# A change to a kernel

A Trainium2 kernel in raw Bass. Each change is traced through the code before it is run; then its result is given, and at the end why.

## The inputs

From the reference program:

~~~python
D_MODEL = 1024
BATCH = 1
SEQ = 512
DEPTH = 1
D_CONV = D_MODEL // 2
CONV_WIDTH = 31
M_INNER = D_MODEL // 2
M_HEADS = 4
M_HEAD_DIM = M_INNER // M_HEADS
QK_CONV_WIDTH = 4
CHUNK = 64
N_GROUPS = 4
E_PER_GROUP = 8
N_EXPERTS = N_GROUPS * E_PER_GROUP
TOP_K = 2
D_EXPERT = D_MODEL // 2
EXPERT_ROWS = 128
RMS_EPS = 1e-6
LN_EPS = 1e-5
IN_WIDTHS = (D_CONV, D_CONV, M_INNER, M_INNER, M_INNER, M_INNER, M_HEADS, M_HEADS, D_MODEL, D_MODEL)
D_IN = 2 * D_CONV + 4 * M_INNER + 2 * M_HEADS + 2 * D_MODEL
DEPTH_2 = 2
N_A_LAYERS = DEPTH_2 // 2
N_B_LAYERS = DEPTH_2 - N_A_LAYERS
A_HEADS = 8
A_DK = 128
A_DV = 128
A_CONV = 4
A_CHUNK = 64
A_QK = A_HEADS * A_DK
A_V = A_HEADS * A_DV
A_IN = 2 * A_QK + 2 * A_V + 2 * A_HEADS
B_HEADS = 16
B_KV_HEADS = 4
B_GROUP = B_HEADS // B_KV_HEADS
B_DH = 64
B_WINDOW = 128
B_BLOCK = 128
FFN_DIM = 2816
FFN_CONV = 3
EPS = 1e-6
_drawn_inputs = setup_inputs
def setup_inputs(seed=0):
    out = dict(first_inputs(seed))
    for name, value in second_inputs(seed + 1).items():
        if name != "x":
            out[name + "_2"] = value
    return out
def setup_inputs(seed=0):
    import zlib
    import numpy as np
    out = dict(_drawn_inputs(seed))
    spreads = {}
    factors = {'g_norm1': 6.671,
     'conv_dw_b': 5.256,
     'conv_ln_g': 8.0,
     'conv_ln_b': 6.669,
     'qk_conv_b': 7.338,
     'm_norm_g': 8.0,
     'g_norm2': 3.239,
     'b_rg': 8.0,
     'b_re': 8.0,
     'kv_norm_2': 3.631,
     'kv_b_2': 3.668,
     'b_norm_2': 6.147,
     'b_b_q_2': 8.0,
     'b_b_o_2': 9.834,
     'f_conv_b_2': 2.992,
     'b_sinks_2': 7.7}
    for name, (base, spread) in spreads.items():
        noise = np.random.default_rng([zlib.crc32(name.encode()), seed]).standard_normal(out[name].shape)
        drawn = base * np.exp(spread * noise) if base else spread * noise
        out[name] = __import__('jax').numpy.asarray(drawn.astype(out[name].dtype))
    for name, factor in factors.items():
        out[name] = (out[name] * factor).astype(out[name].dtype)
    return out
~~~

## The kernel

This version passes the check below. Parts that the changes do not touch are left out, as marked.

~~~python
from contextlib import ExitStack
import numpy as np
import concourse.bass as bass
from concourse import mybir
ALU = mybir.AluOpType
ACT = mybir.ActivationFunctionType
AX = mybir.AxisListType.X
F32 = mybir.dt.float32
F32R = mybir.dt.float32r
I32 = mybir.dt.int32
P = 128
D = 1024
# ... lines 13 to 55 left out
CONSTS = [("ident", P), ("ones", P), ("after", P), ("tri_strict", P), ("tri_incl", P),
# ... lines 57 to 105 left out
def build(nc, xt_in, wada, wall, wexp, w_if, w_router, w_ab, vecs, rows, b_if, cst_in, ints, att_bias, out_t):
# ... lines 107 to 110 left out
    with ctx:
        def sb(name, shape, dt=F32):
            return ctx.enter_context(nc.sbuf_tensor(name, shape, dt))
# ... lines 114 to 118 left out
        PS = ctx.enter_context(nc.psum_tensor("PS", [P, 8, 512], F32))
# ... lines 120 to 154 left out
        ident, ones = C("ident"), C("ones")
# ... lines 156 to 164 left out
        both = sb("both", [P, NG + E])
# ... lines 166 to 185 left out
        rs = [carve(NT) for _ in range(14)]
        r4 = [carve(NT, NG) for _ in range(3)]
        r8 = [carve(NT, EPG) for _ in range(5)]
        asg = [carve(NT, E) for _ in range(6)]
        onehot = [carve(NT, PAIR_ROWS) for _ in range(FIXED)]
        key = [carve(NT, 2) for _ in range(FIXED)]
# ... lines 192 to 194 left out
        er = [carve(E) for _ in range(10)]
# ... lines 196 to 199 left out
        posi = sb("posi", [P, 2, NT], I32)
# ... lines 201 to 327 left out
        def _(sp):
# ... lines 329 to 406 left out
                downs(before)
                rwait(sp, S("m_pc"), done + m_done(-1, 1))
                gates(1, second)
                rwait(sp, S("m_pc"), done + m_done(-1, 3))
                up_second(first[1])
                rwait(sp, S("m_pc"), done + m_done(-1, 5))
                downs(first)
                up_first(1, second[0])
            with sp.Fori(AHEAD, n) as d:
                done = 2 * PRODUCTS * d
                before, first, second = experts(2 * d - 1), experts(2 * d), experts(2 * d + 1)
                rwait(sp, S("m_pc"), done + m_done(-2, 3))
                up_second(before[1])
                rwait(sp, S("m_pc"), done + m_done(-2, 5))
                downs(before)
                gates(0, first)
                up_first(0, first[0])
                rwait(sp, S("m_pc"), done + m_done(-1, 3))
                up_second(first[1])
                rwait(sp, S("m_pc"), done + m_done(-1, 5))
                downs(first)
                gates(1, second)
                up_first(1, second[0])
            last = experts(2 * m + 1)
            rwait(sp, S("m_pc"), 2 * PRODUCTS * m + m_done(0, 3))
            up_second(last[1])
            rwait(sp, S("m_pc"), 2 * PRODUCTS * m + m_done(0, 5))
            downs(last)
            rwait(sp, S("m_sg"), 8 * n)
            for q in range(2):
                rwait(sp, S(f"xg{q}"), rows_in_at(None, n))
            sp.dma_start(wab[:], w_ab).then_inc(S("small2"), 16)
            for u in range(NU1, NU1 + 2):
                sp.dma_start(ring[:, u % 2], wall[u]).then_inc(S(f"unit{u % 2}"), 16)
            rwait(sp, S("sc0"), 32 * n + 16 * NT)
            sp.wait_ge(S("sc1"), 16 * (RESTS + NT))
            rwait(sp, S("m_pc"), 2 * PRODUCTS * n)
            for t in range(NT):
                sp.dma_start(A[:, 4 * t:4 * t + 4, :], y_asg.rearrange("(t p c) d -> t p (c d)", p=P, c=2)[t]).then_inc(S(f"to_A{t}"), 16)
            def load(u):
                if UNITS[u] in ("a_in7", "a_out0"):
                    sp.wait_ge(S("mm"), UNIT_USED[UNITS[u - 1]])
                    slot = 0
                else:
                    sp.wait_ge(S("mm"), UNIT_USED[UNITS[u - 2]])
                    slot = u % 2
                sp.dma_start(ring[:, slot], wall[u]).then_inc(S(f"unit{u % 2}"), 16)
            def load_up(layer):
                u0 = UIDX[f"up{layer}_0"]
                load(u0)
                load(u0 + 1)
                with sp.Fori(0, (FU - 3) // 2) as i:
                    for j in range(2):
                        sp.wait_ge(S("mm"), 8 * i + UNIT_USED[UNITS[u0 + j]])
                        sp.dma_start(ring[:, (u0 + j) % 2], wall[bass.ds(2 * i + u0 + 2 + j, 1)].rearrange("a p k n -> p (a k) n")).then_inc(S(f"unit{(u0 + j) % 2}"), 16)
                load(u0 + FU - 1)
            for u in range(NU1 + 2, UIDX["up0_0"]):
                if u == UIDX["a_out1"]:
                    sp.wait_ge(S("d_sm"), 2 * (NT - 1))
                load(u)
            load_up(0)
            for u in range(UIDX["down0_0"], UIDX["w_q1"] + 1):
                load(u)
            sp.wait_ge(S("xt"), 40)
            sp.dma_start(A[:, 12:20, :], att_bias.rearrange("p a b -> p (a b)").rearrange("p (a b) -> p a b", b=512)).then_inc(S("bias"), 16)
            for u in range(UIDX["w_q1"] + 1, UIDX["up1_0"]):
                load(u)
            load_up(1)
            for u in range(UIDX["down1_0"], NU):
                load(u)
            for q in range(NT):
                sp.wait_ge(S("h"), KD + q + 1)
                sp.dma_start(out_t[q], out_rows[:, q]).then_inc(S("out"), 16)
            sp.wait_ge(S("out"), 16 * NT)
# ... lines 481 to 486 stand in the diff
                freed(pe, g - 2)
                w = ring[:, unit_slot(name)]
                for j in range(4):
                    for k in range(k_tiles):
                        last = mm(PS[:, 4 * (g % 2) + j, :], w[:, k0 + k, j * P:(j + 1) * P], rhs(k), start=k == 0, stop=k == k_tiles - 1)
                    last.then_inc(S("mm"), 1)
            def wait_h(n):
                pe.wait_ge(S("h"), KD * (n + 1))
            def norm(n, bank):
                for k in range(KD):
                    pe.wait_ge(S("sq"), sq_count(n) + k + 1)
                    mm(PS[:, bank, :], ones, sq[:, k % 2, :], start=k == 0, stop=k == KD - 1).then_inc(S("sq_used"), 1)
            def norm_quarters(n):
                for k in range(KD):
                    g = QUARTER * (k % 4)
                    pe.wait_ge(S("sq"), sq_count(n) + k + 1)
                    last = mm(PS[g:g + QUARTER, NORM_BANK[n], :], ones[:, 0:QUARTER], A[:, k, :], start=k < 4, stop=k >= 4)
                last.then_inc(S("sq_used"), 1)
            def norm_total(n):
                pe.wait_ge(S("sq"), sq_count(n + 1))
                mm(PS[:, NORM_BANK[n], :], ones, sq[:, 0, :], start=True, stop=True).then_inc(S("sq_used"), 1)
            pe.wait_ge(S("small"), 32)
            norm(0, 0)
            def ada_rows(a):
                pe.wait_ge(S(ada_sem(a)), 16 * (1 if a < 4 else a // 2))
                w = ada_place(a)
                if 2 <= a < 6:
                    pe.wait_ge(S("ada_ev"), a - 1)
                for k in range(KD):
                    g = QUARTER * (k % 4)
                    last = mm(PS[g:g + QUARTER, ada_bank(a), :], sil_rows[:, k, :], w[:, k, :], start=k < 4, stop=k >= 4)
                last.then_inc(S("ada_row"), 1)
            def ada_cols(a, bank):
                if a < 6:
                    pe.wait_ge(S("ada_ev"), a + 1)
                else:
                    pe.wait_ge(S("ada_used"), a - 5)
                for j in range(4):
                    last = mm(PS[:, bank, 4 * a + j:4 * a + j + 1], ada_sums(a)[:, j * P:(j + 1) * P], ones[:, 0:1], start=True, stop=True)
                last.then_inc(S("ada_sum"), 1)
# ... lines 527 to 533 stand in the diff
                return mm(out, w[1], x_[0], start=False, stop=last_)
            def wait_split(n):
                pe.wait_ge(S("h_lo"), KD * (n + 1 + (MIX_SETS if n else 0)))
            for k in range(KD):
                pe.wait_ge(S("h_lo"), k + 1)
                last = product(PS[0:64, 4, :], (wif_hi[:, k, :], wif_lo[:, k, :]), (x_r[:, k, :], h_r[:, k, :]), k == 0, k == KD - 1)
            last.then_inc(S("if_mm"), 1)
            ada_rows(4)
            def v_rows():
                pe.wait_ge(S("ev_act"), 36)
                for t in range(NT):
                    for hd in range(MH):
                        last = nc.tensor.transpose(PS[:, t, hd * P:(hd + 1) * P], A[:, 16 + hd, t * P:(t + 1) * P], ident)
                last.then_inc(S("gT_mm"), 1)
            def conv_mean():
                pe.wait_ge(S("ev_act"), 38)
                pe.wait_ge(S("cv"), CT)
                for i in range(CT):
                    last = mm(PS[:, 0, :], ones, A[:, 40 + i, :], start=i == 0, stop=i == CT - 1)
                last.then_inc(S("cl_mm"), 1)
            def conv_var():
                for i in range(CT):
                    pe.wait_ge(S("cl_sq"), i + 1)
                    last = mm(PS[:, 3, :], ones, A[:, 4 + i, :], start=i == 0, stop=i == CT - 1)
                last.then_inc(S("cl_mm"), 1)
            def gate_columns():
                pe.wait_ge(S("g_rows"), 1)
                for t in range(NT):
                    last = nc.tensor.transpose(PS[:, 2, 256 + 4 * t:260 + 4 * t], gr[5][:, t * P:(t + 1) * P], ident[0:4, 0:4])
                last.then_inc(S("gT_mm"), 1)
            for g in range(10):
                if g == 1:
                    pe.wait_ge(S("if_ev"), 2)
                freed(pe, g - 2)
                for j in range(4):
                    p = 4 * g + j
                    if (g, j) in MOD_AT:
                        pe.wait_ge(S("mod_ev"), 2 + MOD_AT.index((g, j)))
                    pe.wait_ge(S("w_lo"), p + 1)
                    for k in range(KD):
                        last = product(PS[:, 4 * (g % 2) + j, :], (in_hi(p)[:, k, :], ring_r[:, g % 2, k, j * P:(j + 1) * P]),
                                       (x_r[:, k, :], h_r[:, k, :]), k == 0, k == KD - 1)
                    last.then_inc(S("mm"), 1)
                    if j < 2 and g in (0, 2, 4, 8):
                        n = (0, 2, 4, 8).index(g)
                        ada_cols(4 + 2 * n + j, MOD_BANK[n])
                    if p == 0:
                        ada_rows(5)
                    if p == 36:
                        v_rows()
                    if p == 37:
                        conv_mean()
                        gate_columns()
                    if p == 38:
                        conv_var()
            pe.wait_ge(S("g_rows"), 2)
            pe.wait_ge(S("em"), 3)
            pe.wait_ge(S("gT_ev"), 1)
            def head_maxima(hd):
                mm(PS[:, 4, :], max_of[:, hd * P:(hd + 1) * P], max_rows, start=True, stop=True).then_inc(S("ml_s"), 1)
            def head_scores(hd):
                pe.wait_ge(S("qk"), 2 * hd + 2)
                for s in range(NT):
                    mm(score_place(s), A[:, 48 + hd, s * P:(s + 1) * P], A[:, 44 + hd, s * P:T], start=True, stop=True).then_inc(S("ml_s"), 1)
            pe.wait_ge(S("ev_act"), 39)
            head_maxima(0)
            head_scores(0)
            pe.wait_ge(S("ev_act"), 41)
            for hd in range(MH):
                if hd == 1:
                    pe.wait_ge(S("cl_ev"), 1)
                if hd >= 2:
                    pe.wait_ge(S("ml_ad"), hd - 1)
                for s in range(NT):
                    pe.wait_ge(S("ml_p"), NT * hd + s + 1)
# ... lines 609 to 621 left out
                    mm(PS[:, 4 + hd, :], inverse_of[:, hd * P:(hd + 1) * P], inverse_hi, start=True, stop=False)
                    mm(PS[:, 4 + hd, :], inverse_of[:, hd * P:(hd + 1) * P], inverse_lo, start=False, stop=True).then_inc(S("ml_n"), 1)
            def head_means():
                for hd in range(MH):
                    pe.wait_ge(S("ml_h"), 1 + hd + 1)
                    mm(PS[:, 4 + hd, :], ones, A[:, 8 + hd, :], start=True, stop=True).then_inc(S("ml_mu"), 1)
            def head_vars():
                for hd in range(MH):
                    pe.wait_ge(S("ml_sq"), hd + 1)
                    mm(PS[:, 4 + hd, :], ones, A[:, 12 + hd, :], start=True, stop=True).then_inc(S("ml_var"), 1)
            def out_tile_of(q, u_hi, u_lo):
                slot, ks, cols = out_piece(q)
                pe.wait_ge(S("w_lo"), PIECES_IN + q + 1)
                w_lo = ring_r[:, slot, ks, cols]
                for k in range(CT):
                    last = product(PS[:, mix_bank(q), :], (out_hi(q)[:, k, :], w_lo[:, k, :]), (u_hi(k), u_lo(k)), k == 0, k == CT - 1)
                last.then_inc(S("mm"), 1)
            pe.wait_ge(S("h_lo"), KD + CT)
            for q in range(8):
                if q == 2:
                    inverse_rows()
                    head_means()
                if q == 3:
                    head_vars()
                if q >= 4:
                    pe.wait_ge(S("ev_dve"), q - 3)
                out_tile_of(q, lambda k: h_r[:, k, :], lambda k: h_hi_r[:, 2 + k, :])
            pe.wait_ge(S("ml_std"), MH)
            pe.wait_ge(S("h_lo"), 2 * KD)
            for q in range(8, 16):
                if q >= 12:
                    pe.wait_ge(S("ev_dve"), q - 7)
                out_tile_of(q, lambda k: hid_r[:, 16 + k, :], lambda k: hid_r[:, 8 + k, :])
            def router_logits(ks):
                for k in ks:
                    pe.wait_ge(S("xt"), k + 1)
                    last = mm(PS[HALF * (k % 2):HALF * (k % 2 + 1), 4, :], wg[:, k, :], x[:, k, :], start=k < 2, stop=k >= KD - 2)
                return last
            def square_sums(ks):
                for k in ks:
                    g = QUARTER * (k % 4)
                    pe.wait_ge(S("sq"), sq_count(1) + k + 1)
                    last = mm(PS[g:g + QUARTER, 5, :], ones[:, 0:QUARTER], x2[k], start=k < 4, stop=k >= 4)
                return last
            for p in range(KD):
                if p == KD - 1:
                    pe.wait_ge(S("wg"), 5)
                    pe.wait_ge(S("xt"), KD - 2)
                    mm(PS[:, 7, 0:NG + E], ones, wshift[:, 0, 0:NG + E], start=True, stop=True).then_inc(S("logits"), 1)
                    router_logits(range(KD - 2))
                    square_sums(range(4))
                pe.wait_ge(S("ev_dve"), p + 9)
                pe.wait_ge(S("w_lo"), PIECES_IN + 16 + p + 1)
                for k in range(KD):
                    if p == 0:
                        pe.wait_ge(S("h_lo"), 2 * KD + k + 1)
                    last = product(PS[:, mix_bank(16 + p), :], (in_hi(p)[:, k, :], ring_r[:, unit_slot(f"w_out{p // 4}"), k, (p % 4) * P:(p % 4 + 1) * P]),
                                   (merged_hi(k), a_r(24 + k)[:, 0, :]), k == 0, k == KD - 1)
                last.then_inc(S("mm"), 1)
            router_logits(range(KD - 2, KD)).then_inc(S("logits"), 1)
            square_sums(range(4, KD)).then_inc(S("logits"), 1)
            pe.wait_ge(S("eps"), 8)
            pe.wait_ge(S("rexp"), 1)
            for t in range(NT):
                last = mm(PS[:, 6, 64 * t:64 * t + NG + E], lgT[:, t * P:(t + 1) * P], both[:], start=True, stop=True)
            last.then_inc(S("logits"), 1)
            pe.wait_ge(S("rg"), 1)
            for t in range(NT):
                last = mm(PS[:, 7, 64 + t:65 + t], sums_q[:, t * P:(t + 1) * P], ones[:, 0:1], start=True, stop=True)
            last.then_inc(S("logits"), 1)
            def tokens_T(t):
                if t >= 2:
                    pe.wait_ge(S("ht_ev"), t - 1)
                for k in range(KD):
                    last = nc.tensor.transpose(PS[:, 2 * (t % 2) + k // 4, (k % 4) * P:(k % 4 + 1) * P], x[:, k, t * P:(t + 1) * P], ident)
# ... lines 697 to 706 stand in the diff
                    for lo, n, e, bank in ((0, HALF, 0, 5), (HALF, HALF, 1, 5), (P, QUARTER, 0, 4)):
                        v = 4 * (NT * f + t) + 2 * e
                        last = mm(PS[lo % P:lo % P + n, bank + 2 * f, 0:2], onehot[f][:, t, lo:lo + n], C("mine")[:, v:v + 2], start=t == 0, stop=t == NT - 1)
                last.then_inc(S("rank"), 1)
            pe.wait_ge(S("ht_ev"), NT)
            def rows_T(q, count, rest):
                pe.wait_ge(S(f"xg{q}"), count)
                for k in range(KD):
                    last = nc.tensor.transpose(PS[:, k // 4, (k % 4) * P:(k % 4 + 1) * P], xg[q][0][:, k // 4, (k % 4) * P:(k % 4 + 1) * P], ident)
                last.then_inc(S("m_tr"), 1 if rest else 2)
                if not rest:
                    return
                for k in range(KD):
                    last = nc.tensor.transpose(PS[:, 2, k * QUARTER:(k + 1) * QUARTER], xg[q][1][:, k // 4, (k % 4) * P:(k % 4 + 1) * P], ident[QUARTER * q:QUARTER * (q + 1), QUARTER * q:QUARTER * (q + 1)])
                last.then_inc(S("m_tr"), 1)
            def main_of(bank, w, steps):
                for k in range(KD):
                    for j in range(2):
                        last = mm(PS[HALF * j:HALF * (j + 1), bank, :], x_main[:, k // 4, (k % 4) * P + HALF * j:(k % 4) * P + HALF * (j + 1)],
                                  w[j][:, k, :], start=k == 0, stop=k == KD - 1)
                last.then_inc(S("m_pc"), steps)
            def rest_of(w):
                for k in range(KD):
                    for half in range(2):
                        g = HALF * (k % 2) + QUARTER * half
                        last = mm(PS[g:g + QUARTER, 5, 0:256], x_rest[:, k * QUARTER:(k + 1) * QUARTER], w[0][:, k, 256 * half:256 * (half + 1)],
                                  start=k < 2, stop=k >= KD - 2)
                last.then_inc(S("m_pc"), 1)
            def gate_and_up(d, q, rest):
                steps = 1 if rest else 2
                pe.wait_ge(S(f"wg{q}"), 32 * d + 32)
                pe.wait_ge(S("m_x"), 4 * d + (2 * q + 1))
                main_of(3, moe_gate[q], steps)
                if rest:
                    pe.wait_ge(S("m_x"), 4 * d + (2 * q + 2))
                    pe.wait_ge(S("m_y1"), 2 * d + (q + 1))
                    rest_of(moe_gate[q])
                pe.wait_ge(S(f"wu0{q}"), 16 * d + 16)
                pe.wait_ge(S("wu1"), 32 * d + 16 * (q + 1))
                main_of(4, moe_up[q], steps)
                if rest:
                    pe.wait_ge(S("m_h"), 8 * d + (4 * q + 1))
                    rest_of(moe_up[q])
                pe.wait_ge(S("m_h"), 8 * d + (4 * q + 2))
                for k in range(4):
                    last = nc.tensor.transpose(PS[:, 3, k * P:(k + 1) * P], hid_main[:, k * P:(k + 1) * P], ident)
                last.then_inc(S("m_tr"), 1 if rest else 2)
            def rest_T(d, q):
                pe.wait_ge(S("m_h"), 8 * d + (4 * q + 4))
                for k in range(2):
                    last = nc.tensor.transpose(PS[:, 4, k * HALF:(k + 1) * HALF], hid_rest[:, k * P:(k + 1) * P], ident[0:HALF, 0:HALF])
                last.then_inc(S("m_tr"), 1)
            def down(d, q, rest):
                pe.wait_ge(S("m_ht"), 2 * d + (q + 1))
                pe.wait_ge(S("m_y0"), 2 * d + (q + 1))
                for j in range(2):
                    pe.wait_ge(S(f"wd{j}"), 32 * d + 16 * (q + 1))
                for half in range(2):
                    for k in range(4):
                        for j in range(2):
                            last = mm(PS[HALF * j:HALF * (j + 1), 6 + half, :], hT_main[:, k * P + HALF * j:k * P + HALF * (j + 1)],
                                      moe_dn[j][:, 4 * half + k, :], start=k == 0, stop=k == 3)
                last.then_inc(S("m_pc"), 1 if rest else 2)
                if not rest:
                    return
                pe.wait_ge(S("m_hr"), 2 * d + (q + 1))
                for k in range(4):
                    at = HALF * (k % 2) + QUARTER * (k // 2)
                    for t in range(4):
# ... lines 776 to 782 stand in the diff
                rows_T(1 - q, rows_in_at(p + 1), p + 1 < RESTS)
                rest_T(d, q)
                down(d, q, True)
            n = doubles(pe)
            with pe.Fori(RESTS // 2, n) as d:
                for q in range(2):
# ... lines 789 to 794 stand in the diff
                    last = nc.tensor.transpose(PS[:, k, t * P:(t + 1) * P], A[:, 16 + 2 * t + k // 4, (k % 4) * P:(k % 4 + 1) * P], ident)
                    if t == NT - 1:
                        last.then_inc(S("yT"), 1)
            def w_split(slot, k, cols):
                return w_hi_r[:, k, cols], ring_r[:, slot, k, cols]
            def h_split(k):
                return h_hi_r[:, k, :], h_r[:, k, :]
            def hb_split(k):
                return hb_hi_r[:, k, :], top_r[:, k, :]
            def sgroup(g, rhs, frees=False, sums=None, emptied=None):
                name = GROUPS[g][0][0]
                freed(pe, g - 2)
                for j in range(4):
                    pe.wait_ge(S("w_lo"), split_count(UIDX[name], j))
                    if g == G_WQ and j == 3:
                        pe.wait_ge(S("rT"), 1)
                    if emptied is not None:
                        pe.wait_ge(S("l_ev"), emptied + j + 1)
                    for k in range(KD):
                        last = product(PS[:, 4 * (g % 2) + j, :], w_split(unit_slot(name), k, slice(j * P, (j + 1) * P)), rhs(k), k == 0, k == KD - 1)
                        if frees and j == 3 and k < KD - 1:
                            last.then_inc(S("h_free"), 1)
                    last.then_inc(S("mm"), 1)
                    if sums is not None:
                        pe.wait_ge(S("ev_dve"), EMPTIED[g - 1][1] - 4 + j + 1)
                        pe.wait_ge(S("l_sq"), sums + j + 1)
                        mm(PS[:, 4 * ((g + 1) % 2) + j, :], ones, sq[:, (sums + j) % 2, :], start=True, stop=True).then_inc(S("l_mm"), 1)
            def first_tile(g, split, n):
                name = GROUPS[g][0][0]
                freed(pe, g - 2)
                pe.wait_ge(S("w_lo"), split_count(UIDX[name], 0))
                for k in range(KD):
                    pe.wait_ge(S("h_lo"), KD * (split + MIX_SETS) + k + 1)
                    last = product(PS[:, 4 * (g % 2), :], w_split(unit_slot(name), k, slice(0, P)), h_split(k), k == 0, k == KD - 1)
                last.then_inc(S("mm"), 1)
                freed(pe, g - 1)
                norm_quarters(n)
                other_tiles(g, range(1, 2))
                norm_total(n)
            def some_tiles(g, rhs, tiles):
                name = GROUPS[g][0][0]
                for j in tiles:
                    pe.wait_ge(S("w_lo"), split_count(UIDX[name], j))
                    if g == G_WQ and j == 3:
                        pe.wait_ge(S("rT"), 1)
                    for k in range(KD):
                        last = product(PS[:, 4 * (g % 2) + j, :], w_split(unit_slot(name), k, slice(j * P, (j + 1) * P)), rhs(k), k == 0, k == KD - 1)
                    last.then_inc(S("mm"), 1)
            def other_tiles(g, tiles):
                name = GROUPS[g][0][0]
                for j in tiles:
                    pe.wait_ge(S("w_lo"), split_count(UIDX[name], j))
                    for k in range(KD):
                        last = product(PS[:, 4 * (g % 2) + j, :], w_split(unit_slot(name), k, slice(j * P, (j + 1) * P)), h_split(k), k == 0, k == KD - 1)
                    last.then_inc(S("mm"), 1)
            def a_tile(m, ks=range(KD)):
                pe.wait_ge(S("w_lo"), split_count(NU1 + m // 4, m % 4))
                for k in ks:
                    last = product(PS[:, m, :], w_split(unit_slot(UNITS[NU1 + m // 4]), k, slice((m % 4) * P, (m % 4 + 1) * P)), h_split(k), k == 0, k == KD - 1)
                if ks[-1] == KD - 1:
                    last.then_inc(S("mm"), 1)
            FIRST_KS, LAST_KS = range(KD // 2), range(KD // 2, KD)
            for k in range(KD):
                if k == 5:
                    norm_quarters(2)
                if k == 6:
                    norm_total(2)
                pe.wait_ge(S("h_lo"), KD * (1 + MIX_SETS) + k + 1)
                for m in range(min(k + 1, 4)):
                    if k == m:
                        pe.wait_ge(S("w_lo"), split_count(NU1, m))
                    for kk in range(0 if k == m else k, k + 1):
                        last = product(PS[:, m, :], w_split(unit_slot(UNITS[NU1]), kk, slice(m * P, (m + 1) * P)), h_split(kk), kk == 0, kk == KD - 1)
                    if k == KD - 1:
                        last.then_inc(S("mm"), 1)
# ... lines 870 to 873 left out
            gate_rows(FIRST_KS)
            norm_quarters(3)
            gate_rows(LAST_KS[:1])
            norm_total(3)
            gate_rows(LAST_KS[1:]).then_inc(S("ab_mm"), 1)
            pe.wait_ge(S("ab_ev"), 1)
            a_tile(4)
            pe.wait_ge(S("ab_ev"), 2)
            for t in range(NT):
                last = nc.tensor.transpose(PS[:, 7, 16 * t:16 * t + 16], ab_rows[:, t * P:(t + 1) * P], ident[0:2 * DH, 0:2 * DH])
            last.then_inc(S("ab_mm"), 1)
            a_tile(5)
            pe.wait_ge(S("std"), 4)
            a_tile(6)
            pe.wait_ge(S("ab_ev"), 3)
            a_tile(7)
            for g in range(2, 7):
                sgroup(G_AIN + g, h_split, sums=4 * (g - 2) if g < 6 else None, emptied=4 * (g - 3) if 3 <= g < 7 else None)
            freed(pe, G_AIN + 5)
            pe.wait_ge(S("l_ev"), 16)
            pe.wait_ge(S("g"), 1)
            for c in range(NT):
                last = mm(PS[:, 7, 8 * c:8 * c + 8], C("tri_incl"), dl[1][:, c, :], start=True, stop=True)
            last.then_inc(S("gc_mm"), 1)
            pe.wait_ge(S("a_silu"), 24)
            for t in range(NT):
                if t == 1:
                    pe.wait_ge(S("gc"), 1)
                if t >= 2:
                    pe.wait_ge(S("vt"), t - 1)
                for hd in range(DH):
                    last = nc.tensor.transpose(PS[:, 4 + 2 * (t % 2) + hd // 4, (hd % 4) * P:(hd % 4 + 1) * P], A[:, 46 + hd, t * P:(t + 1) * P], ident)
                last.then_inc(S("vk_mm"), 1)
            def heads(bank, lhs, rhs, sets=(0, 1)):
                for hd in range(4 * sets[0], 4 * sets[-1] + 4):
                    last = mm(PS[:, bank + hd // 4, (hd % 4) * P:(hd % 4 + 1) * P], lhs(hd), rhs(hd), start=True, stop=True)
                return last
            def row_sums(c):
                heads(6 * ((c + 1) % 2), lambda hd: dl[1][:, c, hd:hd + 1].broadcast_to([P, P]), lambda hd: C("tri_incl")).then_inc(S("d_gc"), 1)
            freed(pe, G_AIN + 6)
            pe.wait_ge(S("l_n"), 16)
            for t in range(NT):
                if t == 2:
                    pe.wait_ge(S("vt"), NT)
                    row_sums(0)
                if t >= 2:
                    pe.wait_ge(S("kt"), t - 1)
                for hd in range(DH):
                    last = nc.tensor.transpose(PS[:, 2 * (t % 2) + hd // 4, (hd % 4) * P:(hd % 4 + 1) * P], A[:, 8 + hd, t * P:(t + 1) * P], ident)
                last.then_inc(S("vk_mm"), 1)
            pe.wait_ge(S("kt"), NT - 1)
            row_sums(1)
            pe.wait_ge(S("kt"), NT)
            for c in range(NT):
                cols = slice(c * P, (c + 1) * P)
                if c + 2 < NT:
                    pe.wait_ge(S("d_arg"), c + 1)
                    row_sums(c + 2)
                if c:
                    pe.wait_ge(S("d_ua"), 2 * c - 1)
                heads(2, lambda hd: A[:, 8 + hd, cols], lambda hd: A[:, 8 + hd, cols]).then_inc(S("d_kk"), 1)
                if c:
                    pe.wait_ge(S("d_ua"), 2 * c)
                heads(4, lambda hd: A[:, 8 + hd, cols], lambda hd: A[:, hd, cols]).then_inc(S("d_kk"), 1)
            pe.wait_ge(S("wg"), 7)
            pe.wait_ge(S("d_arg"), NT)
            for j, bank in enumerate(LATE_BANKS):
                for k in range(KD):
                    last = mm(PS[:, bank, :], ring[:, 0, k, j * P:(j + 1) * P], x[:, k, :], start=k == 0, stop=k == KD - 1)
                last.then_inc(S("mm"), 1)
            pe.wait_ge(S("d_ua"), 2 * NT)
            freed(pe, G_AIN + 7)
            pe.wait_ge(S("d_X"), 1)
            for c in range(NT):
                for hd in range(DH):
# ... lines 949 to 965 stand in the diff
                pe.wait_ge(S("d_lv"), c + 1)
# ... lines 967 to 978 stand in the diff
                if c >= 2:
                    pe.wait_ge(S("d_la"), 3 * NT + c)
                heads(2 * (c % 2), lambda hd: k_exp[c][:, hd, :], lambda hd: inv[c][:, hd, :]).then_inc(S("d_lm"), 1)
            def o_transposed(c):
                pe.wait_ge(S("o"), 2 * c + 1)
                for hd in range(DH):
                    last = nc.tensor.transpose(PS[:, 2 * (c % 2) + hd // 4, (hd % 4) * P:(hd % 4 + 1) * P], o_tok[:, hd, :], ident)
                last.then_inc(S("d_ot"), 1)
            pe.wait_ge(S("d_qk"), 2 * NT + 2)
            for c in range(NT):
                cols = slice(c * P, (c + 1) * P)
                o = 2 * (c % 2)
                if c == 0:
                    for s in range(2):
                        heads(4, lambda hd: inv[0][:, hd, :], lambda hd: v_tok[0][:, hd, :], (s,)).then_inc(S("d_um"), 1)
                    pe.wait_ge(S("d_la"), 4 * NT + 1)
                else:
                    for s in range(2):
                        pe.wait_ge(S("d_S"), 2 * (c - 1) + s + 1)
                        for hd in range(4 * s, 4 * s + 4):
                            out = PS[:, 4 + s, (hd % 4) * P:(hd % 4 + 1) * P]
                            mm(out, inv[c][:, hd, :], v_tok[c][:, hd, :], start=True, stop=False)
                            last = mm(out, kw[:, hd, cols], inv[c - 1][:, hd, :], start=False, stop=True)
                        last.then_inc(S("d_um"), 1)
                for s in range(2):
                    pe.wait_ge(S("d_vs"), 2 * c + s + 1)
                    if c + 1 < NT:
                        heads(6, lambda hd: k_tok[c][:, hd, :], lambda hd: sq[:, s, (hd % 4) * P:(hd % 4 + 1) * P], (s,)).then_inc(S("d_sm"), 1)
                if c >= 2:
                    pe.wait_ge(S("o"), 2 * c - 2)
                for s in range(2):
                    for hd in range(4 * s, 4 * s + 4):
                        out = PS[:, o + s, (hd % 4) * P:(hd % 4 + 1) * P]
                        if c:
                            mm(out, q_dec[:, hd, cols], inv[c - 1][:, hd, :], start=True, stop=False)
                        last = mm(out, attn[c][:, hd, :], sq[:, s, (hd % 4) * P:(hd % 4 + 1) * P], start=not c, stop=True)
                    last.then_inc(S("d_om"), 1)
                if c:
                    o_transposed(c - 1)
            def o_split(k, cols=slice(0, T)):
                return hid_r[:, k, cols], h_r[:, k, cols]
            def out_part(j, half, ks):
                cols = slice(256 * half, 256 * half + 256)
                for k in ks:
                    last = product(PS[:, 4 * (G_AOUT % 2) + j, cols], w_split(unit_slot("a_out0"), k, slice(j * P, (j + 1) * P)), o_split(k, cols), k == 0, k == KD - 1)
                return last
            pe.wait_ge(S("o"), 2 * NT - 2)
            pe.wait_ge(S("h_lo"), KD * (2 + MIX_SETS) + 4)
            pe.wait_ge(S("w_lo"), split_count(UIDX["a_out0"], 1))
            freed(pe, G_AOUT - 2)
            out_part(0, 0, range(4))
            o_transposed(NT - 1)
            out_part(0, 0, range(4, KD))
            out_part(1, 0, range(KD))
            wait_split(2)
            for j in range(2):
                out_part(j, 1, range(KD)).then_inc(S("mm"), 1)
            for j in range(2, 4):
                pe.wait_ge(S("w_lo"), split_count(UIDX["a_out0"], j))
                for k in range(KD):
                    last = product(PS[:, 4 * (G_AOUT % 2) + j, :], w_split(unit_slot("a_out0"), k, slice(j * P, (j + 1) * P)), o_split(k), k == 0, k == KD - 1)
                last.then_inc(S("mm"), 1)
            sgroup(G_AOUT + 1, o_split, frees=True)
            def ffn(layer, g_up, g_dn, split, n):
                u0 = UIDX[f"up{layer}_0"]
                first_tile(g_up, split, n)
                other_tiles(g_up, range(2, 4))
                pe.wait_ge(S("std"), n + 1)
                sgroup(g_up + 1, h_split)
                with pe.Fori(0, (FU - 3) // 2) as i:
                    for j in range(2):
                        pe.wait_ge(S("ev_dve"), 8 * i + EMPTIED[g_up + j][1])
                        for t in range(4):
                            pe.wait_ge(S("w_lo"), 8 * i + split_count(u0 + 2 + j, t))
                            for k in range(KD):
# ... lines 1054 to 1056 left out
                for m in range(2):
                    g = g_dn + m
                    freed(pe, g - 2)
                    for ui in range(3):
                        u = UIDX[f"down{layer}_{3 * m + ui}"]
# ... lines 1062 to 1083 left out
            for t in range(NT):
                last = mm(PS[:, 3, t:t + 1], rstd[0:1, t * P:(t + 1) * P], ones[0:1, 0:1], start=True, stop=True)
# ... lines 1086 to 1098 left out
            def weights_T(u):
# ... lines 1100 to 1102 left out
                for i in range(4):
                    for kk in range(0 if u // KVH else 1, 2):
                        n = 2 * i + kk
                        last = nc.tensor.transpose(PS[:, 4 + n // 4, (n % 4) * P:(n % 4 + 1) * P], A[:, p_at(u) + n // 4, (n % 4) * P:(n % 4 + 1) * P], ident)
# ... lines 1107 to 1118 left out
            def rows_out(u):
                pe.wait_ge(S("at_on"), u + 1)
                for i in range(2):
                    last = nc.tensor.transpose(PS[:, 6 + u % 2, 256 + i * P:256 + (i + 1) * P], o_rows(u)[:, i * P:(i + 1) * P], ident)
# ... lines 1123 to 1159 left out
            for q in range(NT):
                mm(PS[:, 4 + q, 0:P], ones, squares[:, 0, q * P:(q + 1) * P], start=True, stop=False)
            for q in range(NT):
                pe.wait_ge(S("sq"), sq_count(7) + KD - 1 + q + 1)
                mm(PS[:, 4 + q, 0:P], ones, squares[:, KD - 1, q * P:(q + 1) * P], start=False, stop=True).then_inc(S("sq_used"), 1)
        @block.scalar
        def _(act):
# ... lines 1167 to 1254 left out
                    act.wait_ge(S("mm"), out_tile(q - 4))
# ... lines 1256 to 1386 left out
                    act.wait_ge(S("mm"), tile_done(u - 1, j) if free_count is None else free_count)
# ... lines 1388 to 1565 left out
            def ffn(layer, g_up):
# ... lines 1567 to 1589 left out
                act.wait_ge(S("mm"), UNIT_USED[f"up{layer}_{FU - 1}"])
                hidden(range(13, FT))
                for u in range(5):
                    for j in range(4):
                        w_hi(UIDX[f"down{layer}_{u}"] + 1, j)
# ... lines 1595 to 1664 left out
        def _(dve):
# ... lines 1666 to 1737 left out
            any_rows = ident[0:SPLIT_ROWS].rearrange("p (a b) -> p a b", a=1).broadcast_to([SPLIT_ROWS, MH, P])
            link(tt(max_rows.rearrange("p (a b) -> p a b", b=P), any_rows, any_rows, ALU.subtract))
            tt(max_of.rearrange("p (a b) -> p a b", b=P), ident[0:SPLIT_ROWS, 0:4].rearrange("p (a b) -> p a b", b=1).broadcast_to([SPLIT_ROWS, MH, P]),
               ident[0:SPLIT_ROWS, 32:36].rearrange("p (a b) -> p a b", b=1).broadcast_to([SPLIT_ROWS, MH, P]), ALU.add)
# ... lines 1742 to 1786 left out
            cp(group_of.rearrange("p (a b) -> p a b", b=QUARTER), ident[0:4, 0:4].rearrange("p (a b) -> p a b", b=1).broadcast_to([4, MH, QUARTER])).then_inc(S("em"), 1)
# ... lines 1788 to 1827 left out
            cp(inverse_of.rearrange("p (a b) -> p a b", b=P), ident.rearrange("p (a b) -> p a b", b=QUARTER)[:, :, 0:1].broadcast_to([P, MH, P]))
# ... lines 1829 to 1846 left out
                dve.wait_ge(S("mm"), out_tile(q))
# ... lines 1848 to 1914 left out
            tt(both[:], ident[:, 0:NG + E], ident[:, HALF:HALF + NG + E], ALU.add).then_inc(S("eps"), 1)
# ... lines 1916 to 2254 left out
            def ffn(layer, g_up, g_dn):
# ... lines 2256 to 2295 left out
                for m in range(2):
                    u = UIDX[f"down{layer}_{3 * m}"]
# ... lines 2298 to 2410 left out
        def _(pool):
# ... lines 2412 to 2498 left out
def pack(I):
# ... lines 2500 to 2502 left out
    def put(name, *slabs):
        o = 0
        for s in slabs:
            wall[UIDX[name], :, o:o + s.shape[1]] = s
            o += s.shape[1]
# ... lines 2508 to 2522 left out
    for l in range(2):
        up, dn = g["f_w_up_2"][l], g["f_w_down_2"][l]
        for i in range(FU):
            u = np.concatenate([slab(up, 0, 8, 256 * i, 256), slab(up, 0, 8, FF + 256 * i, 256)], 2)
            put(f"up{l}_{i}", u)
        for m in range(2):
            for i in range(3):
                put(f"down{l}_{3 * m + i}", slab(dn, 8 * i, 8 if i < 2 else FT - 16, 512 * m))
# ... lines 2531 to 2547 left out
    vecs = np.concatenate([feat(np.ascontiguousarray(src[n])) for n, _ in VECS], 1)
    assert vecs.shape == (P, NVEC)
# ... lines 2550 to 2555 left out
    cst = np.concatenate([np.eye(P), np.ones((P, P)), np.where(f < p, NEG, 0.0), (p < f) * 1.0, (p <= f) * 1.0,
# ... lines 2557 to 2568 left out
def kernel(**inputs):
# ... lines 2570 to 2573 left out
    handles = {name: nc.dram_tensor(name, list(v.shape), mybir.dt.from_np(v.dtype), kind="ExternalInput").ap() for name, v in arrays.items()}
# ... lines 2575 to 2578 left out
~~~

## The check

Each version is built for the chip and then run in the instruction-level simulator with its race detector on. The run must end, and the outputs must be finite and agree with the reference within bounds. A version can fail by a data race, a semaphore race, a deadlock, NaN or inf, wrong values, a read of memory that it has not written, or a refusal by the build. The simulator fills memory that was never written with NaN and refuses most reads of bytes that still belong to an earlier tile.

## Change 1, to the kernel above

~~~diff
--- before.py
+++ after.py
@@ -481,6 +481,9 @@
         @block.tensor
         def _(pe):
             mm = nc.tensor.matmul
+            def spare(out, n):
+                for _ in range(n):
+                    mm(out, ident[:, 0:out.shape[0]], ones, start=True, stop=True)
             def group(g, k_tiles, rhs, k0=0):
                 name = GROUPS[g][0][0]
                 unit_here(pe, name)
@@ -527,7 +530,9 @@
             pe.wait_ge(S("eps"), 7)
             for a in range(4):
                 ada_rows(a)
+                spare(PS[:, 4, 0:P], 2)
                 ada_cols(a, 1)
+            spare(PS[:, 4, 0:P], 10)
             def product(out, w, x_, first, last_):
                 mm(out, w[0], x_[0], start=first, stop=False)
                 mm(out, w[0], x_[1], start=False, stop=False)
@@ -697,10 +702,12 @@
                 last.then_inc(S("ht_mm"), 1)
             for t in range(NT):
                 tokens_T(t)
+            spare(PS[:, 4, 256:256 + P], 8)
             pe.wait_ge(S("asg"), 1)
             every = asg[2].rearrange("p a b -> p (a b)")
             mm(PS[:, 7, 0:NT * E], ones, every, start=True, stop=True)
             mm(PS[:, 6, 0:NT * E], C("tri_strict"), every, start=True, stop=True).then_inc(S("rank"), 1)
+            spare(PS[:, 4, 256:256 + P], 10)
             for f in range(FIXED):
                 pe.wait_ge(S("rg"), 4 + f)
                 for t in range(NT):
@@ -776,7 +783,9 @@
                         last = mm(PS[QUARTER * t:QUARTER * (t + 1), 5, 256:512], hT_rest[:, at:at + QUARTER],
                                   moe_dn[0][:, 4 * (t // 2) + k, 256 * (t % 2):256 * (t % 2 + 1)], start=k == 0, stop=k == 3)
                 last.then_inc(S("m_pc"), 1)
+            spare(PS[:, 3, 0:P], 13)
             rows_T(0, 32, True)
+            spare(PS[:, 3, 0:P], 7)
             for p in range(RESTS):
                 d, q = p // 2, p % 2
                 gate_and_up(d, q, True)
@@ -789,6 +798,7 @@
                     gate_and_up(d, q, False)
                     rows_T(1 - q, rows_in_at(2 * d + (q + 1), d + q), False)
                     down(d, q, False)
+            spare(PS[:, 2, 0:P], 44)
             for t in range(NT):
                 pe.wait_ge(S("y_sum"), t + 1)
                 for k in range(KD):
@@ -949,17 +959,20 @@
                     for lo in (0, 64):
                         last = mm(PS[lo + 32:lo + 64, c, hd * 32:hd * 32 + 32], inv[c][lo:lo + 32, hd, lo + 32:lo + 64], inv_t[lo:lo + 32, DH * c + hd, 0:32], start=True, stop=True)
                 last.then_inc(S("d_lm"), 1)
+            spare(PS[:, 7, 256:384], 7)
             pe.wait_ge(S("d_X"), 3)
             for c in range(NT):
                 pe.wait_ge(S("d_la"), c + 2)
                 for hd in range(DH):
                     for lo in (0, 64):
                         mm(PS[lo:lo + 32, 4 + c, hd * 32:hd * 32 + 32], q5[lo:lo + 64, c, hd * 32:hd * 32 + 32], inv[c][lo:lo + 64, hd, lo + 32:lo + 64], start=True, stop=True)
+                spare(PS[0:32, 3, 256:384], 2)
             pe.wait_ge(S("d_X"), 4)
             for c in range(NT):
                 for hd in range(DH):
                     last = mm(PS[0:64, 4 + c, 256 + hd * 32:288 + hd * 32], inv[c][0:64, hd, 0:64], q5[0:64, c, hd * 32:hd * 32 + 32], start=True, stop=True)
                 last.then_inc(S("d_lm"), 1)
+                spare(PS[0:64, 3, 256:384], 2)
             for c in range(NT):
                 if c == 0:
                     pe.wait_ge(S("d_X"), 5)
@@ -967,12 +980,14 @@
                 for hd in range(DH):
                     last = mm(PS[64:128, c, hd * 64:hd * 64 + 64], inv[c][0:64, hd, 64:128], inv_t[0:64, DH * c + hd, :], start=True, stop=True)
                 last.then_inc(S("d_lm"), 1)
+                spare(PS[0:64, 3, 256:384], 2)
             for c in range(NT):
                 pe.wait_ge(S("d_lv"), NT + c + 1)
                 pe.wait_ge(S("d_la"), NT + 2 * c + 3)
                 for hd in range(DH):
                     last = mm(PS[0:64, 4 + c, hd * 64:hd * 64 + 64], q6[64:128, c, hd * 64:hd * 64 + 64], inv[c][64:128, hd, 64:128], start=True, stop=True)
                 last.then_inc(S("d_lm"), 1)
+                spare(PS[0:64, 3, 256:384], 2)
             pe.wait_ge(S("ke"), NT)
             for c in range(NT):
                 pe.wait_ge(S("d_lv"), 2 * NT + c + 1)
~~~

### Trace

1. The hunks in order.
 - `spare(out, n)`: issues n matmuls of `ident[:, 0:out.shape[0]]` against `ones`, each `start=True, stop=True`, no semaphore.
 - Ada rows: 2 spares per `a` in bank 4, columns 0:128, then 10 more.
 - Routing: 8, then 10, in bank 4, columns 256:384.
 - MoE entry: 13 and 7 in bank 3, columns 0:128.
 - After the MoE loop: 44 in bank 2, columns 0:128.
 - Block inverse: 7 in bank 7, columns 256:384; then pairs in bank 3, columns 256:384, on partitions 0:32 in the first loop and 0:64 in four... to be counted in step 7.

2. Operand legality. `mm = nc.tensor.matmul` precedes the `def`. `PS[:, 4, 0:P]` has shape (128, 128), so the stationary operand is `ident[:, 0:128]`, K=128, M=128, N=128. `PS[0:32, ...]` gives `ident[:, 0:32]`, output 32x128; `PS[0:64, ...]` gives 64x128. Every output stays in one bank and starts at partition 0. `ident` and `ones` come from the same `C(...)` block of constants; `norm(0, 0)` reads `ones` before the first spare, after `pe.wait_ge(S("small"), 32)`. `cst` begins with `np.eye(P), np.ones((P, P))`. The load lines are left out, but `ident` lies beside `ones` in that array. All values are finite. No semaphore count moves.

3. Ada, bank 4. Could `ada_bank(a)` be 4, so the spare destroys rows not yet copied out? Its definition is left out, but its uses bound it. `if 2 <= a < 6: pe.wait_ge(S("ada_ev"), a - 1)` makes a=2 wait for 1, a=3 for 2, a=4 for 3, a=5 for 4: the reuse pattern of two alternating banks. The gate product writes `PS[0:64, 4, :]` and increments `if_mm`; `ada_rows(4)` follows at once, waiting only for `ada_ev` 3, and writes all four quadrants of its bank. `if_ev` is awaited only at g==1. Were bank(4) equal to 4, the unread gate product would be lost. `ada_rows(5)` at p==0 is also before that wait, so it is not bank 4 either. With the alternation, a=0 to 3 likely do not use bank 4 either. `norm(0, 0)` uses bank 0 and `ada_cols(a, 1)` bank 1.
 The ten spares after the loop precede the gate product, whose k=0 matmul has `start=True`. The Trainium skill (PSUM) states that matmuls start and complete in program order. The product therefore overwrites the spare values on partitions 0:64. Closed.

4. Routing, bank 4. The last contents are `router_logits`: `PS[HALF * (k % 2):..., 4, :]`, all 512 columns. Is a reader still busy? The PE has since waited for `eps` 8 and `rexp` 1 and issued `mm(PS[:, 6, ...], lgT[:, t * P:(t + 1) * P], both[:], ...)`. `lgT` with `both` (adding row r and row r+64) is the copied pair of halves, so the bank was read before that matmul could be legal. The spare stands after this and after `tokens_T`, whose outputs lie in banks 0 to 3.
 Next user: the rank loop's `(P, QUARTER, 0, 4)` tuple, written to `PS[0:32, 4 + 2 * f, 0:2]`, accumulating over t. A `start=True` inside that accumulation would clear its bits, but both bursts stand before `for f in range(FIXED)`. For f=0, t=0 the group sets its own start and t=3 ends it. Banks 6 and 7, holding the `rank` sums another engine reads, are not touched by the second burst. Closed.

5. MoE entry, bank 3. `tokens_T(3)` writes banks 2 and 3. `tokens_T(t)` for t>=2 waits for `ht_ev` t-1, thus one count per token tile; `pe.wait_ge(S("ht_ev"), NT)` stands before the function definitions and so is executed before the 13 spares. All four tiles are copied out. `rows_T(0, 32, True)` writes banks 0, 1 and 2. The 7 spares go to bank 3, then `main_of(3, ...)` starts each half with `start=k == 0`. No reader of bank 3 has work before `m_pc` rises. Closed by the `ht_ev` wait.

6. After the loop, bank 2. Its writers are the rest transposes, `PS[:, 2, k * QUARTER:...]`, only with `rest` true. Each one made is consumed: p=0 by the `rows_T(0, 32, True)` call, later p by `rows_T(1 - q, ..., p + 1 < RESTS)`, and `gate_and_up(d, q, True)` waits for `m_x` 4d+2q+2 before `rest_of`. For p = RESTS-1 the next call is rest-free. In the `Fori` body `rows_T(..., False)` returns after banks 0 and 1; the last trip leaves a transpose perhaps still being read there, but in no other bank. Gate, up and hidden transposes sit in 3 and 4, rests in 5 (or 4), down in 6 and 7. Bank 2 is idle on all 44 matmuls. The y transposes then wait for `y_sum` and overwrite columns of bank 2, following in PE order. Closed.

7. Inverse, bank 7, then the count left open in step 1: the bank-3 pairs stand in four loops, one with 0:32 and three with 0:64.
 Bank 7 earlier held `row_sums`, at banks `6 * ((c + 1) % 2)` and the next, and is a plausible late bank. `d_arg` NT is awaited before the late tiles; `freed(pe, G_AIN + 7)`, the group loaded as `a_in7`, is awaited before the first inverse level. `EMPTIED` and `LATE_BANKS` are left out, though the first level itself overwrites banks 0 to 3 on that wait. The later user is c=3 of the next level, `PS[lo:lo + 32, 7, 0:256]`, with its own starts. No group is open. Closed on the printed waits.

8. First pair loop: the sharpest case. The level before wrote `PS[lo + 32:lo + 64, c, ...]`, partitions 32:64 and 96:128 of banks 0 to 3. At c=0 the PE has `d_la` 2 only, which covers bank 0; bank 3 may still be under copy to `q5[.., 3]`. Does the spare collide with that read? It writes partitions 0:32, quadrant 0; the result lies in quadrants 1 and 3. The Trainium skill (PSUM) reports accesses to different quadrants of one bank as clean, and says `start` clears only the quadrants written. Columns 256:384 also lie outside the result's 0:256, so no bytes overlap. The copying instruction is left out; a read of all 128 partitions would collide, yet only quadrants 1 and 3 hold results. At c=3, `d_la` is 5 and bank 3's copy is done.

9. Second pair loop: `PS[0:64, 3, ...]` includes quadrant 1. `d_la` 5 was already met in the previous loop's c=3, and both halves of `q5[.., 3]` were read by PE under that wait. Closed.
 Third: level writes `PS[64:128, c, 0:512]`; c=3 writes bank 3, quadrants 2 and 3, and the spare writes 0 and 1. Row tiles 0:64 and K=128 meet in one bank but in separate quadrants. A concurrent copy to `q6[64:128, 3]` reads quadrants 2 and 3. Closed.
 Fourth: at c=0, `d_lv` is 5, so bank 3's upper half may still be under copy; the spare again stays in 0:64. The following `heads(2 * (c % 2), ...)` reaches bank 3 at c=1 with `start=True`, later in PE order. Closed.

10. No semaphore hazard or deadlock is added: spares wait for nothing and increment nothing. Every spare value is overwritten or never read. The riskiest access is the 0:32 write of bank 3 beside the pending `q5` copy; the line that closes it is `PS[lo + 32:lo + 64, c, ...]`, which puts the result in other quadrants. The remaining doubt is the left-out copy and the left-out late banks. The forecast is a pass.

Verdict before the run: it passes the check (chance of passing: 83 in 100).

### Result

The version passed the check. It also gave the right result on a Trainium2 chip.

## Why change 1 passed

A near version failed with a data race:

~~~text
PsumBankConflict: PSUM bank conflict (core 0): PE WRITE(PS) and the earlier DVE READ(PS) both use PSUM bank 4, partitions 0-31, and nothing orders them: the earlier instruction is DVE instruction #475 and engine PE is only synchronized with DVE instructions through #473.
Prior Instruction I-11786 : DVE TensorTensor out=[dt.int32@idx_set+2:[[8, 32], [1, 2]]] in=[dt.float32@PS_set+2048:[[4096, 32], [1, 2]], dt.float32@cst_set+828:[[862, 32], [1, 2]]] op=AluOpType.add  update:S[posi]++1
[cut]
~~~

From that version to this one:

~~~diff
--- before.py
+++ after.py
@@ -784,7 +784,7 @@
                                   moe_dn[0][:, 4 * (t // 2) + k, 256 * (t % 2):256 * (t % 2 + 1)], start=k == 0, stop=k == 3)
                 last.then_inc(S("m_pc"), 1)
-            spare(PS[:, 4, 256:256 + P], 13)
+            spare(PS[:, 3, 0:P], 13)
             rows_T(0, 32, True)
-            spare(PS[:, 4, 256:256 + P], 7)
+            spare(PS[:, 3, 0:P], 7)
             for p in range(RESTS):
                 d, q = p // 2, p % 2
@@ -960,5 +960,5 @@
                         last = mm(PS[lo + 32:lo + 64, c, hd * 32:hd * 32 + 32], inv[c][lo:lo + 32, hd, lo + 32:lo + 64], inv_t[lo:lo + 32, DH * c + hd, 0:32], start=True, stop=True)
                 last.then_inc(S("d_lm"), 1)
-            spare(PS[0:64, 3, 256:384], 7)
+            spare(PS[:, 7, 256:384], 7)
             pe.wait_ge(S("d_X"), 3)
             for c in range(NT):
@@ -967,5 +967,5 @@
                     for lo in (0, 64):
                         mm(PS[lo:lo + 32, 4 + c, hd * 32:hd * 32 + 32], q5[lo:lo + 64, c, hd * 32:hd * 32 + 32], inv[c][lo:lo + 64, hd, lo + 32:lo + 64], start=True, stop=True)
-                spare(PS[0:64, 3, 256:384], 2)
+                spare(PS[0:32, 3, 256:384], 2)
             pe.wait_ge(S("d_X"), 4)
             for c in range(NT):
~~~

The easiest place to break is the 13-matmul burst at MoE entry: it has no wait of its own, and the PE last waited for `pe.wait_ge(S("ht_ev"), NT)`. That count belongs to the token transposes, whose t=3 pass fills banks 2 and 3; likely it proves bank 3 copied out, since the copying lines are left out. Here `spare(PS[:, 3, 0:P], 13)` needs only that.

The near version put this burst in bank 4. The rank loop had just written `PS[0:32, 4, 0:2]` there (tuple `(P, QUARTER, 0, 4)`, f=0). The message names the DVE read of it: `PS_set+2048` is 4 x 512, the start of bank 4, on 32 partitions and 2 columns, with `update:S[posi]++1`. It is DVE #475; the PE is synchronized only through #473.

Columns 256:384 do not help: the Trainium skill's PSUM page says disjoint columns of one bank and quadrant still collide, and the message counts by bank and partitions too. The burst now avoids that bank. The next printed PE writer of bank 4, `main_of(4, ...)`, follows the `xg0` wait in `rows_T`; that gather likely uses `posi`, but those lines are left out.

The trace in hindsight. The forecast was right. Step 5 decided it: `ht_ev` NT covers bank 3, and `rows_T` writes only banks 0, 1 and 2. Step 1 is false in "0:64 in four": three loops use 0:64, as step 7 corrects. Step 3 is false in "waiting only for `ada_ev` 3": `ada_rows(4)` first waits on `S(ada_sem(a))` too, which does not change its conclusion.

Step 4 placed the rank group in bank 4 but did not follow its DVE reader, the read that the near version hit; step 10 ranked another access as riskiest. Steps 3, 4, 7 and 8 leaned on left-out copies or bank tables (`ada_bank`, `EMPTIED`, `LATE_BANKS`, the `q5` copy). The simulator pass settles those doubts for the checker, and the correct chip run is reported separately.

To carry over. When filler matmuls that wait for nothing are added to the PE queue, find the last reader on another engine of the chosen PSUM bank and quadrants, and the PE wait that already covers it; unused columns of the same bank give no protection.
